# A change to a kernel

A Trainium2 kernel in Tile. Each change is traced through the code before it is run; then its result is given, and at the end why.

## The reference

~~~python
import numpy as np
def setup_inputs():
    return {
        "x": np.random.randn(8192, 8192).astype(np.float32),
    }
def reference(x: np.ndarray) -> np.ndarray:
    return np.std(x, axis=1)
import numpy as _np_drawn
_drawn = setup_inputs
def setup_inputs():
    _np_drawn.random.seed(6380020)
    return _drawn()
~~~

## The kernel

This version passes the check below.

~~~python
from contextlib import ExitStack
import concourse.bass as bass
import concourse.tile as tile
from concourse import bass_utils, mybir
from concourse._compat import with_exitstack
FP32 = mybir.dt.float32
ACTF = mybir.ActivationFunctionType
ALU = mybir.AluOpType
@with_exitstack
def kernel_body(
    ctx: ExitStack,
    tc: tile.TileContext,
    x: bass.AP,
    out: bass.AP,
):
    ctx.enter_context(tc.tile_critical(sync_engine=mybir.EngineType.Pool))
    nc = tc.nc
    P = nc.NUM_PARTITIONS
    R, C = x.shape
    N = float(C)
    F = nc.vector.BN_STATS_FMAX
    SD = nc.vector.BN_STATS_DIM
    AX = mybir.AxisListType.X
    TR = 4
    E = 16
    G = (R // P - TR) // 2
    GA = (R // P - E) // 2
    B0 = 2 * (G - 1)
    T0 = 2 * GA * P
    xg = x[0:T0, :].rearrange("(g p j) m -> g p (j m)", g=GA, p=P, j=2)
    xe = x[T0:R, :].rearrange("(p e) m -> p (e m)", p=P)
    xg = [xg[g] for g in range(GA)] + [xe[:, 2 * k * C:2 * (k + 1) * C] for k in range(G - GA)]
    xt_rows = [xe[:, (E - TR + t) * C:(E - TR + t + 1) * C] for t in range(TR)]
    out_g = out[0:T0].rearrange("(g q) -> g q", q=2 * P)
    out_e = out[T0:R].rearrange("(p e) -> p e", p=P)
    ACT_ROW = 3072
    N_D = float(C - ACT_ROW)
    H = C // 2
    pieces = [(3072, 768), (1536, 1024), (1024, 0), (1024, 512), (512, 0), (512, 0), (256, 0), (256, 0)]
    def sb(name, shape, dt=FP32):
        return ctx.enter_context(nc.sbuf_tensor(name, shape, dt))[:]
    def sem(name):
        return ctx.enter_context(nc.semaphore(name))
    NBUF = 3
    buf = [sb(f"x{i}", [P, 2 * C]) for i in range(NBUF)]
    dump = sb("dump", [P, C], mybir.dt.uint8)
    s_all = sb("s_all", [P, 2 * G + TR])
    q_all = sb("q_all", [P, 2 * G + TR])
    half = sb("half", [P, 2])
    agg = sb("agg", [P, 2 * G + TR - 1 - B0, 2])
    ident = sb("ident", [P, P])
    cinv = sb("cinv", [P, 1])
    nd = sb("nd", [P, 1])
    vN = sb("vN", [P, 2 * G])
    m2 = sb("m2", [P, 2 * G])
    u, w, uq, wq = (sb(n, [P, TR]) for n in ("u", "w", "uq", "wq"))
    t3 = sb("t3", [P, TR - 1])
    warm = sb("warm", [P, 1])
    fin = sb("fin", [P, 2])
    std_e = sb("std_e", [P, E])
    std_g = sb("std_g", [GA, P, 2])
    n_act = sum(1 for _, a in pieces if a)
    n_bn = sum(-(-(n - a) // F) for n, a in pieces)
    tri = sb("tri", [P, 3 * n_act + n_bn * SD])
    q_p = sb("q_p", [P, n_act])
    m_p = sb("m_p", [P, n_act])
    bns = [sb(f"bn{i}", [P, (C - ACT_ROW) // F * SD]) for i in range(2)]
    ps_g = ctx.enter_context(nc.psum_tensor("ps_g", [GA, 2, P], FP32))[:]
    class Line:
        def __init__(self, eng, name):
            self.eng, self.sem, self.n = eng, sem(name), 0
        def did(self, ins):
            ins.then_inc(self.sem, 1)
            self.n += 1
            return self.n
        def need(self, line, n):
            self.eng.wait_ge(line.sem, n)
    V = Line(nc.vector, "v")
    A = Line(nc.scalar, "a")
    Q = Line(nc.gpsimd, "q")
    T = Line(nc.tensor, "t")
    free, token, row_done, squared = sem("free"), sem("token"), sem("row_done"), sem("squared")
    lane = [sem(f"lane{i}") for i in range(NBUF)]
    NT = 4 + len(pieces)
    tail = [sem(f"tail{i}") for i in range(NT)]
    done_g, done_e = sem("done_g"), sem("done_e")
    def landed(g):
        return lane[g % NBUF], 16 * (g // NBUF + 1)
    xl, xa, xb = (buf[k % NBUF] for k in (G - 1, G, G + 1))
    for eng in (nc.vector, nc.scalar):
        eng.addr_align(128, offset=0, max_nops=0)
    def load(dst, src, s):
        nc.sync.dma_start(out=dst, in_=src).then_inc(s, 16)
    for g in range(G):
        if g >= NBUF:
            nc.sync.wait_ge(free, g - NBUF + 1)
        load(buf[g % NBUF], xg[g], lane[g % NBUF])
    nc.sync.wait_ge(free, G - NBUF + 1)
    for i, t in enumerate((0, 1)):
        load(xa[:, i * C:(i + 1) * C], xt_rows[t], tail[i])
    nc.sync.wait_ge(free, G - NBUF + 2)
    for h in range(2):
        load(xb[:, h * H:(h + 1) * H], xt_rows[2][:, h * H:(h + 1) * H], tail[2 + h])
    c0 = 0
    for i, (n, _) in enumerate(pieces):
        load(xb[:, C + c0:C + c0 + n], xt_rows[3][:, c0:c0 + n], tail[4 + i])
        c0 += n
    def q_op(op, *args, **kw):
        Q.need(Q, Q.n)
        return Q.did(op(*args, **kw))
    q_warm = Q.did(nc.gpsimd.memset(warm, 1.0))
    Q.did(nc.gpsimd.memset(ident, 1.0))
    q_ident = q_op(nc.gpsimd.affine_select, out=ident, in_=ident, compare_op=ALU.is_equal,
                   fill=0.0, base=0, pattern=[[-1, P]], channel_multiplier=1)
    Q.did(nc.gpsimd.memset(cinv, 1.0 / N))
    Q.did(nc.gpsimd.memset(nd, N_D))
    for j, a in enumerate(a for _, a in pieces if a):
        Q.did(nc.gpsimd.memset(tri[:, 3 * j:3 * j + 1], float(a)))
    v_group = []
    for g in range(G - 1):
        nc.vector.wait_ge(*landed(g))
        v_group.append(V.did(nc.vector.reduce_sum(
            out=s_all[:, 2 * g:2 * g + 2],
            in_=buf[g % NBUF].rearrange("p (j m) -> p j m", j=2), axis=AX)))
    def squash(src, n, func, acc, scale=1.0):
        A.need(A, A.n)
        return nc.scalar.activation(out=dump[:, 0:n], in_=src, func=func, scale=scale, accum_out=acc)
    LOOPS = (G - 1) // NBUF
    A.need(Q, q_warm)
    A.did(nc.scalar.activation(out=warm, in_=warm, func=ACTF.Sqrt))
    with nc.scalar.Fori(0, LOOPS * 2 * NBUF, 2 * NBUF) as col:
        for b in range(NBUF):
            nc.scalar.wait_ge(token, 1)
            nc.scalar.nop().then_inc(token, -1)
            for j in range(2):
                squash(buf[b][:, j * C:(j + 1) * C], C, ACTF.Square,
                       q_all[:, bass.ds(col + (2 * b + j), 1)]).then_inc(row_done, 1)
                nc.scalar.wait_ge(row_done, 1)
                nc.scalar.nop().then_inc(row_done, -1)
            nc.scalar.nop().then_inc(squared, 1)
    a_group = {}
    for g in range(LOOPS * NBUF, G - 1):
        nc.scalar.wait_ge(*landed(g))
        for j in range(2):
            a_group[g] = A.did(squash(buf[g % NBUF][:, j * C:(j + 1) * C], C, ACTF.Square,
                                      q_all[:, 2 * g + j:2 * g + j + 1]))
    a_groups = A.n
    for g in range(G - 1):
        if g < LOOPS * NBUF:
            nc.tensor.wait_ge(*landed(g))
            nc.tensor.nop().then_inc(token, 1)
        T.need(V, v_group[g])
        if g in a_group:
            T.need(A, a_group[g])
        else:
            nc.tensor.wait_ge(squared, g + 1)
        nc.tensor.nop().then_inc(free, 1)
    def bn_cols(bn, k, src):
        n = src.shape[1]
        for d0 in range(0, n, F):
            V.did(nc.vector.bn_stats(out=bn[:, k * SD:(k + 1) * SD], in_=src[:, d0:min(n, d0 + F)]))
            k += 1
        return k
    def aggregated(out_ap, bn):
        V.need(V, V.n)
        return V.did(nc.vector.bn_aggr(out=out_ap, in_=bn))
    def shared(r, parts):
        bn = bns[r % 2]
        k = 0
        for i, (src, arrived) in enumerate(parts):
            a = ACT_ROW // len(parts)
            qa, sa = (q_all[:, r:r + 1], s_all[:, r:r + 1]) if i == 0 else (half[:, 1:2], half[:, 0:1])
            nc.scalar.wait_ge(*arrived)
            A.did(squash(src[:, 0:a], a, ACTF.Square, qa))
            A.did(squash(src[:, 0:a], a, ACTF.Copy, sa))
            nc.vector.wait_ge(*arrived)
            k = bn_cols(bn, k, src[:, a:src.shape[1]])
        aggregated(agg[:, r - B0, :], bn)
    def joined(out_ap, r0, r1):
        n = r1 - r0
        ndb = nd.to_broadcast((P, n))
        cb = cinv.to_broadcast((P, n))
        dm, dv = agg[:, r0 - B0:r1 - B0, 0], agg[:, r0 - B0:r1 - B0, 1]
        u_, w_ = uq[:, 0:n], wq[:, 0:n]
        q_op(nc.gpsimd.tensor_mul, u_, dm, dm)
        q_op(nc.gpsimd.tensor_add, u_, u_, dv)
        q_op(nc.gpsimd.tensor_mul, u_, u_, ndb)
        q_op(nc.gpsimd.tensor_add, u_, u_, q_all[:, r0:r1])
        q_op(nc.gpsimd.tensor_mul, w_, dm, ndb)
        q_op(nc.gpsimd.tensor_add, w_, w_, s_all[:, r0:r1])
        q_op(nc.gpsimd.tensor_mul, w_, w_, w_)
        q_op(nc.gpsimd.tensor_mul, w_, w_, cb)
        return q_op(nc.gpsimd.tensor_sub, out_ap, u_, w_)
    def v_op(op, *args, **kw):
        V.need(V, V.n)
        return V.did(op(*args, **kw))
    last = landed(G - 1)
    V.need(A, a_groups)
    v_op(nc.vector.scalar_tensor_tensor, out=m2[:, 0:B0], in0=s_all[:, 0:B0], scalar=1.0 / N,
         in1=s_all[:, 0:B0], op0=ALU.mult, op1=ALU.mult)
    v_op(nc.vector.tensor_sub, vN[:, 0:B0], q_all[:, 0:B0], m2[:, 0:B0])
    shared(B0, [(xl[:, 0:C], last)])
    shared(B0 + 1, [(xl[:, C:2 * C], last)])
    a_pair = A.n
    shared(2 * G, [(xa[:, 0:C], (tail[0], 16))])
    V.need(A, a_pair)
    dm, dv = agg[:, 0:2, 0], agg[:, 0:2, 1]
    u_, w_ = u[:, 0:2], w[:, 0:2]
    v_op(nc.vector.tensor_mul, u_, dm, dm)
    v_op(nc.vector.tensor_add, u_, u_, dv)
    v_op(nc.vector.scalar_tensor_tensor, out=u_, in0=u_, scalar=N_D, in1=q_all[:, B0:2 * G],
         op0=ALU.mult, op1=ALU.add)
    V.did(nc.vector.scalar_tensor_tensor(out=w_, in0=dm, scalar=N_D, in1=s_all[:, B0:2 * G],
                                         op0=ALU.mult, op1=ALU.add))
    v_op(nc.vector.scalar_tensor_tensor, out=w_, in0=w_, scalar=1.0 / N, in1=w_,
         op0=ALU.mult, op1=ALU.mult)
    v_groups = v_op(nc.vector.tensor_sub, vN[:, B0:2 * G], u_, w_)
    vg = vN[:, 0:2 * GA].rearrange("p (g j) -> p g j", j=2)
    T.need(V, v_groups)
    T.need(Q, q_ident)
    for j in range(2):
        T.did(nc.tensor.transpose(ps_g[:, j, :], vg[:, :, j], ident))
    shared(2 * G + 1, [(xa[:, C:2 * C], (tail[1], 16))])
    A.need(T, T.n)
    for j in range(2):
        a_std = A.did(nc.scalar.activation(out=std_g[:, :, j], in_=ps_g[:, j, :], func=ACTF.Sqrt,
                                           scale=1.0 / N))
    A.did(nc.scalar.activation(out=std_e[:, 0:E - TR], in_=vN[:, 2 * GA:2 * G], func=ACTF.Sqrt,
                               scale=1.0 / N))
    nc.sync.wait_ge(A.sem, a_std)
    nc.sync.dma_start(out=out_g, in_=std_g.rearrange("g p j -> g (p j)")).then_inc(done_g, 16)
    r = 2 * G + 2
    shared(r, [(xb[:, 0:H], (tail[2], 16)), (xb[:, H:C], (tail[3], 16))])
    v_blocks, a_blocks = V.n, A.n
    c0, k, j = C, 0, 0
    for i, (n, a) in enumerate(pieces):
        src = xb[:, c0:c0 + n]
        if a:
            cnt, mean, m2v = (tri[:, 3 * j + e:3 * j + e + 1] for e in range(3))
            nc.scalar.wait_ge(tail[4 + i], 16)
            A.did(squash(src[:, 0:a], a, ACTF.Copy, mean, scale=1.0 / a))
            A.did(squash(src[:, 0:a], a, ACTF.Square, q_p[:, j:j + 1]))
            if j == 0:
                Q.need(V, v_blocks)
                Q.need(A, a_blocks)
                q_op(nc.gpsimd.tensor_add, s_all[:, r:r + 1], s_all[:, r:r + 1], half[:, 0:1])
                q_op(nc.gpsimd.tensor_add, q_all[:, r:r + 1], q_all[:, r:r + 1], half[:, 1:2])
                q_t3 = joined(t3, 2 * G, r + 1)
            Q.need(A, A.n)
            q_op(nc.gpsimd.tensor_mul, m_p[:, j:j + 1], mean, mean)
            q_op(nc.gpsimd.tensor_mul, m_p[:, j:j + 1], m_p[:, j:j + 1], cnt)
            q_op(nc.gpsimd.tensor_sub, m2v, q_p[:, j:j + 1], m_p[:, j:j + 1])
            j += 1
        nc.vector.wait_ge(tail[4 + i], 16)
        k = bn_cols(tri[:, 3 * n_act:], k, src[:, a:n])
        c0 += n
    A.need(Q, q_t3)
    A.did(nc.scalar.activation(out=std_e[:, E - TR:E - 1], in_=t3, func=ACTF.Sqrt, scale=1.0 / N))
    V.need(Q, Q.n)
    v_fin = aggregated(fin, tri)
    A.need(V, v_fin)
    A.did(nc.scalar.activation(out=std_e[:, E - 1:E], in_=fin[:, 1:2], func=ACTF.Sqrt))
    nc.sync.wait_ge(A.sem, A.n)
    nc.sync.dma_start(out=out_e, in_=std_e).then_inc(done_e, 16)
    nc.sync.wait_ge(done_g, 16)
    nc.sync.wait_ge(done_e, 16)
_INS = ['x']
_OUTS = [((8192,), 'float32')]
def kernel(**inputs):
    import numpy as _np
    import concourse.bacc as _bacc
    import concourse.tile as _tile
    from concourse import mybir as _mybir
    from concourse.bass_utils import run_bass_kernel_spmd as _run
    nc = _bacc.Bacc("TRN2", target_bir_lowering=False, num_devices=1)
    arrays, args = {}, []
    for name in _INS:
        a = _np.ascontiguousarray(inputs[name])
        if a.dtype.kind in "iu":
            a = a.astype(_np.int64)
        arrays[f"in_{name}_dram"] = a
        args.append(nc.dram_tensor(f"in_{name}_dram", a.shape, _mybir.dt.from_np(a.dtype), kind="ExternalInput").ap())
    for i, (shape, dtype) in enumerate(_OUTS):
        dt = _mybir.dt.from_np(_np.dtype(dtype))
        args.append(nc.dram_tensor(f"out_{i}_dram", shape, dt, kind="ExternalOutput").ap())
    with _tile.TileContext(nc) as tc:
        kernel_body(tc, *args)
    r = _run(nc, [arrays], core_ids=[0])
    got = tuple(r.results[0][f"out_{i}_dram"] for i in range(len(_OUTS)))
    return got[0]
~~~

## The check

Each version is built for the chip and then run in the instruction-level simulator with its race detector on. The run must end, and the outputs must be finite and agree with the reference within bounds. A version can fail by a data race, a semaphore race, a deadlock, NaN or inf, wrong values, a read of memory that it has not written, or a refusal by the build. The simulator fills memory that was never written with NaN and refuses most reads of bytes that still belong to an earlier tile. Tile gives a tile its slot at its first write; tiles of one tag take their slots in the order in which the code first writes them, while other ready work may be reordered; a deadlock over slots is found when the kernel is built. The race detector takes semaphore waits and drains, with what follows from them, as order. Queue order serves between TensorE's matmuls and transposes, except in the row-tile case below; on another engine it does not order a compute instruction's write after an earlier compute instruction's read, whatever the distance. It also counts as data races, when nothing orders them, two engines on one PSUM bank and 32-partition quadrant, reads included; two matmuls from different row tiles of one tiling mode into one bank and quadrant; and two Pool instructions in which different Q7 cores both read or both write the same 16 partitions, the cores being counted from each operand's start partition. A wait on an engine's compute instruction covers its earlier compute instructions. Most reads of SBUF or PSUM bytes last written under another tensor's name are refused, padding included.

## Change 1, to the kernel above

~~~diff
--- before.py
+++ after.py
@@ -13,8 +13,9 @@
     x: bass.AP,
     out: bass.AP,
 ):
+    nc = tc.nc
+    nc.vector.addr_align(128, offset=0, max_nops=0)
     ctx.enter_context(tc.tile_critical(sync_engine=mybir.EngineType.Pool))
-    nc = tc.nc
     P = nc.NUM_PARTITIONS
     R, C = x.shape
     N = float(C)
@@ -34,9 +35,8 @@
     out_g = out[0:T0].rearrange("(g q) -> g q", q=2 * P)
     out_e = out[T0:R].rearrange("(p e) -> p e", p=P)
     ACT_ROW = 3072
-    N_D = float(C - ACT_ROW)
     H = C // 2
-    pieces = [(3072, 768), (1536, 1024), (1024, 0), (1024, 512), (512, 0), (512, 0), (256, 0), (256, 0)]
+    pieces = [(3072, 1024), (2048, 1024), (1024, 0), (1024, 512), (512, 0), (256, 0), (256, 0)]
     def sb(name, shape, dt=FP32):
         return ctx.enter_context(nc.sbuf_tensor(name, shape, dt))[:]
     def sem(name):
@@ -44,27 +44,19 @@
     NBUF = 3
     buf = [sb(f"x{i}", [P, 2 * C]) for i in range(NBUF)]
     dump = sb("dump", [P, C], mybir.dt.uint8)
-    s_all = sb("s_all", [P, 2 * G + TR])
-    q_all = sb("q_all", [P, 2 * G + TR])
-    half = sb("half", [P, 2])
-    agg = sb("agg", [P, 2 * G + TR - 1 - B0, 2])
+    s_all, q_all, m2g, vN = (sb(n, [P, 2 * G]) for n in ("s_all", "q_all", "m2g", "vN"))
+    agg = sb("agg", [P, TR + 1, 2])
+    fin = sb("fin", [P, 2])
     ident = sb("ident", [P, P])
-    cinv = sb("cinv", [P, 1])
-    nd = sb("nd", [P, 1])
-    vN = sb("vN", [P, 2 * G])
-    m2 = sb("m2", [P, 2 * G])
-    u, w, uq, wq = (sb(n, [P, TR]) for n in ("u", "w", "uq", "wq"))
-    t3 = sb("t3", [P, TR - 1])
     warm = sb("warm", [P, 1])
-    fin = sb("fin", [P, 2])
     std_e = sb("std_e", [P, E])
     std_g = sb("std_g", [GA, P, 2])
-    n_act = sum(1 for _, a in pieces if a)
-    n_bn = sum(-(-(n - a) // F) for n, a in pieces)
-    tri = sb("tri", [P, 3 * n_act + n_bn * SD])
-    q_p = sb("q_p", [P, n_act])
-    m_p = sb("m_p", [P, n_act])
-    bns = [sb(f"bn{i}", [P, (C - ACT_ROW) // F * SD]) for i in range(2)]
+    counts = [a for _, a in pieces if a]
+    def triples(name, cols, n):
+        return sb(name, [P, 3 * n + sum(-(-c // F) for c in cols) * SD])
+    tris = [triples(f"tri{i}", [C - ACT_ROW], 1) for i in range(2)]
+    tri_h = triples("tri_h", [H - ACT_ROW // 2] * 2, 2)
+    tri = triples("tri", [n - a for n, a in pieces], len(counts))
     ps_g = ctx.enter_context(nc.psum_tensor("ps_g", [GA, 2, P], FP32))[:]
     class Line:
         def __init__(self, eng, name):
@@ -87,8 +79,6 @@
     def landed(g):
         return lane[g % NBUF], 16 * (g // NBUF + 1)
     xl, xa, xb = (buf[k % NBUF] for k in (G - 1, G, G + 1))
-    for eng in (nc.vector, nc.scalar):
-        eng.addr_align(128, offset=0, max_nops=0)
     def load(dst, src, s):
         nc.sync.dma_start(out=dst, in_=src).then_inc(s, 16)
     for g in range(G):
@@ -105,26 +95,25 @@
     for i, (n, _) in enumerate(pieces):
         load(xb[:, C + c0:C + c0 + n], xt_rows[3][:, c0:c0 + n], tail[4 + i])
         c0 += n
-    def q_op(op, *args, **kw):
-        Q.need(Q, Q.n)
-        return Q.did(op(*args, **kw))
     q_warm = Q.did(nc.gpsimd.memset(warm, 1.0))
     Q.did(nc.gpsimd.memset(ident, 1.0))
-    q_ident = q_op(nc.gpsimd.affine_select, out=ident, in_=ident, compare_op=ALU.is_equal,
-                   fill=0.0, base=0, pattern=[[-1, P]], channel_multiplier=1)
-    Q.did(nc.gpsimd.memset(cinv, 1.0 / N))
-    Q.did(nc.gpsimd.memset(nd, N_D))
-    for j, a in enumerate(a for _, a in pieces if a):
-        Q.did(nc.gpsimd.memset(tri[:, 3 * j:3 * j + 1], float(a)))
+    Q.need(Q, Q.n)
+    q_ident = Q.did(nc.gpsimd.affine_select(out=ident, in_=ident, compare_op=ALU.is_equal,
+                                            fill=0.0, base=0, pattern=[[-1, P]],
+                                            channel_multiplier=1))
+    for t, cs in ((tris[0], [ACT_ROW]), (tris[1], [ACT_ROW]), (tri_h, [ACT_ROW // 2] * 2),
+                  (tri, counts)):
+        for j, a in enumerate(cs):
+            q_counts = Q.did(nc.gpsimd.memset(t[:, 3 * j:3 * j + 1], float(a)))
     v_group = []
     for g in range(G - 1):
         nc.vector.wait_ge(*landed(g))
         v_group.append(V.did(nc.vector.reduce_sum(
             out=s_all[:, 2 * g:2 * g + 2],
             in_=buf[g % NBUF].rearrange("p (j m) -> p j m", j=2), axis=AX)))
-    def squash(src, n, func, acc, scale=1.0):
-        A.need(A, A.n)
-        return nc.scalar.activation(out=dump[:, 0:n], in_=src, func=func, scale=scale, accum_out=acc)
+    def squash(src, n, func, acc, to=None, **kw):
+        return nc.scalar.activation(out=dump[:, 0:n] if to is None else to, in_=src, func=func,
+                                    accum_out=acc, **kw)
     LOOPS = (G - 1) // NBUF
     A.need(Q, q_warm)
     A.did(nc.scalar.activation(out=warm, in_=warm, func=ACTF.Sqrt))
@@ -142,6 +131,7 @@
     for g in range(LOOPS * NBUF, G - 1):
         nc.scalar.wait_ge(*landed(g))
         for j in range(2):
+            A.need(A, A.n)
             a_group[g] = A.did(squash(buf[g % NBUF][:, j * C:(j + 1) * C], C, ACTF.Square,
                                       q_all[:, 2 * g + j:2 * g + j + 1]))
     a_groups = A.n
@@ -155,109 +145,68 @@
         else:
             nc.tensor.wait_ge(squared, g + 1)
         nc.tensor.nop().then_inc(free, 1)
-    def bn_cols(bn, k, src):
-        n = src.shape[1]
-        for d0 in range(0, n, F):
-            V.did(nc.vector.bn_stats(out=bn[:, k * SD:(k + 1) * SD], in_=src[:, d0:min(n, d0 + F)]))
-            k += 1
-        return k
-    def aggregated(out_ap, bn):
-        V.need(V, V.n)
-        return V.did(nc.vector.bn_aggr(out=out_ap, in_=bn))
-    def shared(r, parts):
-        bn = bns[r % 2]
-        k = 0
-        for i, (src, arrived) in enumerate(parts):
-            a = ACT_ROW // len(parts)
-            qa, sa = (q_all[:, r:r + 1], s_all[:, r:r + 1]) if i == 0 else (half[:, 1:2], half[:, 0:1])
-            nc.scalar.wait_ge(*arrived)
-            A.did(squash(src[:, 0:a], a, ACTF.Square, qa))
-            A.did(squash(src[:, 0:a], a, ACTF.Copy, sa))
+    class Row:
+        def __init__(self, tri, counts):
+            self.tri, self.counts, self.j, self.k = tri, counts, 0, 3 * len(counts)
+        def take(self, src, a, arrived):
+            n = src.shape[1]
+            if a:
+                assert self.counts[self.j] == a
+                mean, m2 = (self.tri[:, 3 * self.j + e:3 * self.j + e + 1] for e in (1, 2))
+                nc.scalar.wait_ge(*arrived)
+                A.did(squash(src[:, 0:a], a, ACTF.Copy, mean, scale=1.0 / a))
+                A.need(A, A.n)
+                A.did(squash(src[:, 0:a], a, ACTF.Square, m2, to=src[:, 0:a], scale=-1.0, bias=mean))
+                self.j += 1
             nc.vector.wait_ge(*arrived)
-            k = bn_cols(bn, k, src[:, a:src.shape[1]])
-        aggregated(agg[:, r - B0, :], bn)
-    def joined(out_ap, r0, r1):
-        n = r1 - r0
-        ndb = nd.to_broadcast((P, n))
-        cb = cinv.to_broadcast((P, n))
-        dm, dv = agg[:, r0 - B0:r1 - B0, 0], agg[:, r0 - B0:r1 - B0, 1]
-        u_, w_ = uq[:, 0:n], wq[:, 0:n]
-        q_op(nc.gpsimd.tensor_mul, u_, dm, dm)
-        q_op(nc.gpsimd.tensor_add, u_, u_, dv)
-        q_op(nc.gpsimd.tensor_mul, u_, u_, ndb)
-        q_op(nc.gpsimd.tensor_add, u_, u_, q_all[:, r0:r1])
-        q_op(nc.gpsimd.tensor_mul, w_, dm, ndb)
-        q_op(nc.gpsimd.tensor_add, w_, w_, s_all[:, r0:r1])
-        q_op(nc.gpsimd.tensor_mul, w_, w_, w_)
-        q_op(nc.gpsimd.tensor_mul, w_, w_, cb)
-        return q_op(nc.gpsimd.tensor_sub, out_ap, u_, w_)
-    def v_op(op, *args, **kw):
-        V.need(V, V.n)
-        return V.did(op(*args, **kw))
-    last = landed(G - 1)
+            for d0 in range(a, n, F):
+                V.did(nc.vector.bn_stats(out=self.tri[:, self.k:self.k + SD],
+                                         in_=src[:, d0:min(n, d0 + F)]))
+                self.k += SD
+            self.a = A.n
+        def aggregate(self, out_ap):
+            V.need(A, self.a)
+            V.need(V, V.n)
+            return V.did(nc.vector.bn_aggr(out=out_ap, in_=self.tri[:, 0:self.k]))
     V.need(A, a_groups)
-    v_op(nc.vector.scalar_tensor_tensor, out=m2[:, 0:B0], in0=s_all[:, 0:B0], scalar=1.0 / N,
-         in1=s_all[:, 0:B0], op0=ALU.mult, op1=ALU.mult)
-    v_op(nc.vector.tensor_sub, vN[:, 0:B0], q_all[:, 0:B0], m2[:, 0:B0])
-    shared(B0, [(xl[:, 0:C], last)])
-    shared(B0 + 1, [(xl[:, C:2 * C], last)])
-    a_pair = A.n
-    shared(2 * G, [(xa[:, 0:C], (tail[0], 16))])
-    V.need(A, a_pair)
-    dm, dv = agg[:, 0:2, 0], agg[:, 0:2, 1]
-    u_, w_ = u[:, 0:2], w[:, 0:2]
-    v_op(nc.vector.tensor_mul, u_, dm, dm)
-    v_op(nc.vector.tensor_add, u_, u_, dv)
-    v_op(nc.vector.scalar_tensor_tensor, out=u_, in0=u_, scalar=N_D, in1=q_all[:, B0:2 * G],
-         op0=ALU.mult, op1=ALU.add)
-    V.did(nc.vector.scalar_tensor_tensor(out=w_, in0=dm, scalar=N_D, in1=s_all[:, B0:2 * G],
-                                         op0=ALU.mult, op1=ALU.add))
-    v_op(nc.vector.scalar_tensor_tensor, out=w_, in0=w_, scalar=1.0 / N, in1=w_,
-         op0=ALU.mult, op1=ALU.mult)
-    v_groups = v_op(nc.vector.tensor_sub, vN[:, B0:2 * G], u_, w_)
+    V.need(V, V.n)
+    V.did(nc.vector.scalar_tensor_tensor(out=m2g[:, 0:B0], in0=s_all[:, 0:B0], scalar=1.0 / N, in1=s_all[:, 0:B0],
+                                         op0=ALU.mult, op1=ALU.mult))
+    V.need(V, V.n)
+    v_groups = V.did(nc.vector.tensor_sub(vN[:, 0:B0], q_all[:, 0:B0], m2g[:, 0:B0]))
     vg = vN[:, 0:2 * GA].rearrange("p (g j) -> p g j", j=2)
     T.need(V, v_groups)
     T.need(Q, q_ident)
     for j in range(2):
         T.did(nc.tensor.transpose(ps_g[:, j, :], vg[:, :, j], ident))
-    shared(2 * G + 1, [(xa[:, C:2 * C], (tail[1], 16))])
-    A.need(T, T.n)
-    for j in range(2):
-        a_std = A.did(nc.scalar.activation(out=std_g[:, :, j], in_=ps_g[:, j, :], func=ACTF.Sqrt,
-                                           scale=1.0 / N))
-    A.did(nc.scalar.activation(out=std_e[:, 0:E - TR], in_=vN[:, 2 * GA:2 * G], func=ACTF.Sqrt,
-                               scale=1.0 / N))
+    V.need(Q, q_counts)
+    A.need(A, A.n)
+    last = landed(G - 1)
+    parts = [[(xl[:, 0:C], ACT_ROW, last)], [(xl[:, C:2 * C], ACT_ROW, last)],
+             [(xa[:, 0:C], ACT_ROW, (tail[0], 16))], [(xa[:, C:2 * C], ACT_ROW, (tail[1], 16))],
+             [(xb[:, h * H:(h + 1) * H], ACT_ROW // 2, (tail[2 + h], 16)) for h in range(2)]]
+    for r, ps in enumerate(parts):
+        row = Row(tris[r % 2] if r < 4 else tri_h, [a for _, a, _ in ps])
+        for p in ps:
+            row.take(*p)
+        v_rows = row.aggregate(agg[:, r, :])
+        if r == 1:
+            A.need(T, T.n)
+            for j in range(2):
+                a_std = A.did(nc.scalar.activation(out=std_g[:, :, j], in_=ps_g[:, j, :],
+                                                   func=ACTF.Sqrt, scale=1.0 / N))
+            A.did(nc.scalar.activation(out=std_e[:, 0:E - TR - 2], in_=vN[:, 2 * GA:B0],
+                                       func=ACTF.Sqrt, scale=1.0 / N))
     nc.sync.wait_ge(A.sem, a_std)
     nc.sync.dma_start(out=out_g, in_=std_g.rearrange("g p j -> g (p j)")).then_inc(done_g, 16)
-    r = 2 * G + 2
-    shared(r, [(xb[:, 0:H], (tail[2], 16)), (xb[:, H:C], (tail[3], 16))])
-    v_blocks, a_blocks = V.n, A.n
-    c0, k, j = C, 0, 0
+    row = Row(tri, counts)
+    c0 = C
     for i, (n, a) in enumerate(pieces):
-        src = xb[:, c0:c0 + n]
-        if a:
-            cnt, mean, m2v = (tri[:, 3 * j + e:3 * j + e + 1] for e in range(3))
-            nc.scalar.wait_ge(tail[4 + i], 16)
-            A.did(squash(src[:, 0:a], a, ACTF.Copy, mean, scale=1.0 / a))
-            A.did(squash(src[:, 0:a], a, ACTF.Square, q_p[:, j:j + 1]))
-            if j == 0:
-                Q.need(V, v_blocks)
-                Q.need(A, a_blocks)
-                q_op(nc.gpsimd.tensor_add, s_all[:, r:r + 1], s_all[:, r:r + 1], half[:, 0:1])
-                q_op(nc.gpsimd.tensor_add, q_all[:, r:r + 1], q_all[:, r:r + 1], half[:, 1:2])
-                q_t3 = joined(t3, 2 * G, r + 1)
-            Q.need(A, A.n)
-            q_op(nc.gpsimd.tensor_mul, m_p[:, j:j + 1], mean, mean)
-            q_op(nc.gpsimd.tensor_mul, m_p[:, j:j + 1], m_p[:, j:j + 1], cnt)
-            q_op(nc.gpsimd.tensor_sub, m2v, q_p[:, j:j + 1], m_p[:, j:j + 1])
-            j += 1
-        nc.vector.wait_ge(tail[4 + i], 16)
-        k = bn_cols(tri[:, 3 * n_act:], k, src[:, a:n])
+        row.take(xb[:, c0:c0 + n], a, (tail[4 + i], 16))
         c0 += n
-    A.need(Q, q_t3)
-    A.did(nc.scalar.activation(out=std_e[:, E - TR:E - 1], in_=t3, func=ACTF.Sqrt, scale=1.0 / N))
-    V.need(Q, Q.n)
-    v_fin = aggregated(fin, tri)
+    A.need(V, v_rows)
+    A.did(nc.scalar.activation(out=std_e[:, E - TR - 2:E - 1], in_=agg[:, :, 1], func=ACTF.Sqrt))
+    v_fin = row.aggregate(fin)
     A.need(V, v_fin)
     A.did(nc.scalar.activation(out=std_e[:, E - 1:E], in_=fin[:, 1:2], func=ACTF.Sqrt))
     nc.sync.wait_ge(A.sem, A.n)
~~~

### Trace

1. Hunks in order.
   - `nc = tc.nc` and the vector `addr_align` move ahead of `tile_critical`; the scalar `addr_align` goes.
   - `N_D` goes; `pieces` becomes seven entries.
   - Buffers: `s_all`, `q_all`, `m2g`, `vN` are [P, 2G]. `agg` is [P, 5, 2]. `half`, `bns`, `cinv`, `nd`, `u`, `w`, `t3`, `q_p`, `m_p` go. `tris[0..1]` and `tri_h` appear, and `tri` is now built by `triples`.
   - Pool: `q_op` goes; memsets fill the count columns, the last one being `q_counts`.
   - `squash` loses its `A.need(A, A.n)` and gains `to`; the leftover groups carry the wait themselves.
   - `shared`, `joined`, `v_op` give way to `Row.take` and `Row.aggregate`; rows 0 to 4 and the last row go through them.
   - The group arithmetic is reduced to columns 0:B0; the Sqrt before the last reads `agg[:, :, 1]` for five rows.

2. Constants. R/P = 64, so G = (64-4)/2 = 30, GA = (64-16)/2 = 24, B0 = 58. `pieces` sums to 3072+2048+1024+1024+512+256+256 = 8192, and NT = 4+7 = 11 matches the tail loads. Taking F = 512 and SD = 6 as sample figures, a `tris` buffer has 3 + 10·6 = 63 columns, `tri_h` has 6 + 10·6 = 66, and `tri` has 9 + 12·6 = 81. Whatever F is, the `take` loop `range(a, n, F)` makes ceil((n-a)/F) records, the same count as `triples`. The widths agree.

3. Output columns. The Sqrt after r = 1 writes `std_e[:, 0:10]` from `vN[:, 48:58]`, ten columns each. The Sqrt of `agg[:, :, 1]` writes `std_e[:, 10:15]`, five columns. `fin` supplies column 15. All 16 columns are written.

4. Does removal of the wait in `squash` race on `dump`? Inside the Fori each squash is followed by `nc.scalar.wait_ge(row_done, 1)`, so the next one starts after it has finished. The two leftover groups (27, 28) have `A.need(A, A.n)`. Before row 0 there is `A.need(A, A.n)`. In `take`, Copy writes `dump`, then `A.need(A, A.n)` waits for it, then Square writes `to=src[:, 0:a]`. The next Copy therefore follows a wait that covers the previous Copy. Ordered.

5. The in-place Square. It reads and writes `src[:, 0:a]`, while Vector reads only `src[:, a:n]`. The Copy that read the same bytes is covered by the `A.need(A, A.n)` between them, as is `mean`, read as `bias`. The value is (mean - x)², summed into `m2`, so the triple is (count, mean, M2). ACTIVATE computes func(scale·in + bias) and takes a [P,1] bias, so the operand is legal. The buffer is not loaded again afterwards. The earlier group readers are covered through `free` before the tail loads of `xa` (free ≥ 28) and `xb` (free ≥ 29).

6. Who writes the counts before `bn_aggr`? Pool memsets do, and `V.need(Q, q_counts)` stands before the rows on Vector. `aggregate` waits on `self.a`, taken after that row's ScalarE instructions, and on `V.n`. The reads in `bn_aggr` are all covered.

7. Reuse of `tris`: `Row(tris[r % 2] if r < 4 else tri_h, ...)`. Rows 0 and 2 share `tris[0]`; rows 1 and 3 share `tris[1]`.
   - Row 0: ScalarE writes columns 1 and 2 of `tris[0]`; Vector's `bn_aggr` reads `tri[:, 0:63]`, columns 1 and 2 included.
   - Row 2: ScalarE's Copy writes column 1 through `accum_out=mean`, and Square writes column 2.
   
   Question: what makes the row 2 Copy follow the row 0 `bn_aggr`?

8. The waits met by ScalarE before the row 2 Copy, one by one.
   - Waits on `A` cover only ScalarE's own instructions.
   - `nc.scalar.wait_ge(lane[2], 160)` for rows 0 and 1 waits on the load of group 29, which waited on `free` ≥ 27. That knows nothing of rows.
   - `A.need(T, T.n)` after r = 1 waits on the transposes. They follow `T.need(V, v_groups)`, and `v_groups` is the `tensor_sub` issued on Vector before row 0's first `bn_stats`. It does not cover the row 0 `bn_aggr`.
   - `wait_ge(tail[0], 16)`: that load waited on `free` ≥ 28, raised by TensorE after `v_group[27]` and `a_group[27]`, both before the rows.
   
   The only `A.need(V, ...)` on rows are `A.need(V, v_rows)` and `A.need(V, v_fin)`, after every row has been issued on ScalarE. `V.need(A, self.a)` points the other way: it holds Vector for ScalarE, never ScalarE for Vector.

9. So the row 2 Copy and Square writes to `tris[0][:, 1:3]` are unordered against the row 0 `bn_aggr` read. ScalarE may run ahead: it does 2·3072 elements a row, while Vector does 5120 plus an aggregate, so a real overtaking is not excluded either. Row 3 against row 1 on `tris[1]` has the same hole. In the old code `bns` was written only by Vector, and the `V.need(V, V.n)` in row 1's `aggregated` ordered that reuse; the ScalarE writer of the shared buffer is new.

10. Vector's own reuse: row 2's `bn_stats` into `tris[0]` follow row 1's `aggregate`, whose `V.need(V, V.n)` covers the row 0 `bn_aggr`. That half closes. `tri_h` and `tri` are each used by one row, so they carry no reuse.

11. Remaining places. `std_e[:, 0:10]` reads `vN`, ordered through TensorE's wait on `v_groups` and `A.need(T, T.n)`. `ps_g` is read after both transposes. `nc.sync.wait_ge(A.sem, a_std)` precedes the `std_g` store, and the last `A.n` precedes the `std_e` store. No wait cycle appears: ScalarE waits on Vector directly only at the end, for `v_rows` and `v_fin`, whose own needs were issued earlier on ScalarE, and its waits through TensorE and the loads reach only Vector's group work up to `v_groups`, whose needs on ScalarE were issued earlier too. For the `addr_align` now outside the critical section, the Trainium skill does not say; nothing printed shows a refusal.

12. Weighing: shapes, counts and values hold, and the build shows no visible obstacle. The missing order between ScalarE's row 2 writes and Vector's row 0 `bn_aggr` on `tris[0]` exists on every schedule as an unordered pair, so the race detector should report it first, before any wrong value. The forecast is a data race.

Verdict before the run: it fails with a data race (chance of passing: 4 in 100).

### Result

The version failed with a data race.

~~~text
RaceCondition: Single-core race (core 0)
WRITE(tri0) without proper synchronization with prior op READ(tri0) which is DVE instruction #42, but this WRITE is only synchronized with DVE instructions through #31.
Prior Instruction I-412 : DVE BNStatsAggregate wait:S[v]>=41 out=[dt.float32@agg_set:[[10, 128], [1, 2]]] in=[dt.float32@tri0_set:[[63, 128], [1, 63]]]  update:S[v]++1
Current Instruction I-436 : ACT Activation wait:S[tail0]>=16 out=[dt.uint8@dump_set:[[8192, 128], [1, 3072]], dt.float32@tri0_set+1:[[63, 128], [1, 1]]] in=[dt.float32@x0_set:[[16384, 128], [1, 3072]], 0, 0.0003255208333333333, 0] func=ActivationFunctionType.Copy  update:S[a]++1
~~~

## Trying a fix

Steps 7 to 9 found it: I-412 is row 0's `bn_aggr`, DVE #42, reading `tri0`; I-436 is row 2's Copy, writing column 1. ScalarE's cover ends at #31, `v_groups`. Separate buffers for rows 0 to 3 remove this reuse and row 3's, without holding ScalarE for Vector.

~~~diff
--- before.py
+++ after.py
@@ -55,5 +55,5 @@
     def triples(name, cols, n):
         return sb(name, [P, 3 * n + sum(-(-c // F) for c in cols) * SD])
-    tris = [triples(f"tri{i}", [C - ACT_ROW], 1) for i in range(2)]
+    tris = [triples(f"tri{i}", [C - ACT_ROW], 1) for i in range(4)]
     tri_h = triples("tri_h", [H - ACT_ROW // 2] * 2, 2)
     tri = triples("tri", [n - a for n, a in pieces], len(counts))
@@ -102,5 +102,5 @@
                                             fill=0.0, base=0, pattern=[[-1, P]],
                                             channel_multiplier=1))
-    for t, cs in ((tris[0], [ACT_ROW]), (tris[1], [ACT_ROW]), (tri_h, [ACT_ROW // 2] * 2),
+    for t, cs in (*((t, [ACT_ROW]) for t in tris), (tri_h, [ACT_ROW // 2] * 2),
                   (tri, counts)):
         for j, a in enumerate(cs):
@@ -187,5 +187,5 @@
              [(xb[:, h * H:(h + 1) * H], ACT_ROW // 2, (tail[2 + h], 16)) for h in range(2)]]
     for r, ps in enumerate(parts):
-        row = Row(tris[r % 2] if r < 4 else tri_h, [a for _, a, _ in ps])
+        row = Row(tris[r] if r < 4 else tri_h, [a for _, a, _ in ps])
         for p in ps:
             row.take(*p)
~~~

Each row now has its own triples, so no ScalarE write follows another row's aggregate. The memset loop fills all four count columns before `q_counts`, which Vector awaits. The two added buffers take 504 bytes a partition; with `buf` and `dump` at 204800 bytes and the small tensors near 4 KiB, the total stays under 208 KiB. The main remaining risk is a later fault that the race hid, but the other orders recount as closed. Chance of passing: 92 in 100.

The patched version passed the check.

The run confirms that the race on `tri0` is gone and that no other fault stood behind it in the check; the patched version was not run on a chip. The patch cures the fault: rows 0 to 3 share no triples, so row 3's reuse of `tris[1]` goes too, though no message named it. It gives up 504 bytes a partition and adds no wait. The three hunks were tested only together.

## Why change 1 failed

The deciding rule comes from the message: a write needs order after another engine's earlier read of the same bytes. Before the change ScalarE wrote no `bns` buffer; Vector alone reused it, under its own `V.need(V, V.n)`.

The Trainium skill's architecture overview says that engines synchronize only through semaphores and calls unsynced concurrent access a real hazard. So a chip is exposed too: a late Vector could read row 2's mean as row 0's (not run).

The trace in hindsight. The forecast was right. Step 8 decided it: it followed ScalarE's waits before row 2's Copy and ended at `v_groups`, where the message ends too. Step 7 named the pair, and the printed 63 columns agree with step 2's sample F = 512 and SD = 6. Step 9's second place, row 3 against row 1 on `tris[1]`, is real in the printed code. The patched version keeps the moved `addr_align`, which settles step 11's doubt about the build.

To carry over. When a change lets a second engine write into a buffer that alternates between rows, look for an order from the earlier row's reader to that engine's write, by a wait on the reader or through a chain of waits over other engines. A wait in the opposite direction, or the reader's own engine waiting on itself, does not by itself protect the reuse.
